# A change to a kernel

A Trainium2 kernel in raw Bass. Each change is traced through the code before it is run; then its result is given, and at the end why.

## The inputs

From the reference program:

~~~python
D_MODEL = 1024
BATCH = 1
SEQ = 512
DEPTH = 1
N_META = 16
BLOCK = 128
META_PAD = BLOCK - N_META
HEAD_DIM = 64
SB_HEADS = (D_MODEL // 2) // HEAD_DIM
RWKV_HEADS = (D_MODEL // 2) // HEAD_DIM
SB_WIDTH = SB_HEADS * HEAD_DIM
RWKV_WIDTH = RWKV_HEADS * HEAD_DIM
MIX_WIDTH = SB_WIDTH + RWKV_WIDTH
D_FF = 2816
W_LORA = 32
A_LORA = 32
G_LORA = 96
N_RWKV_COLS = 3 * RWKV_WIDTH + W_LORA + A_LORA + G_LORA
IN_COLS = 3 * SB_WIDTH + N_RWKV_COLS
RMS_EPS = 1e-6
LNX_EPS = 64e-5
GRID_W = 64
A_HEADS = 4
B_HEADS = 8
NA_ROWS_MAX = 8
NA_COLS = 16
C_HEADS = 8
C_KV_HEADS = 2
WINDOW = 128
T5_BUCKETS = 32
T5_MAX_DIST = 128
N_BRANCH = 3
BRANCH_W = 512
A_COLS = 3 * A_HEADS * 2 * HEAD_DIM
B_COLS = 3 * B_HEADS * HEAD_DIM
C_COLS = (C_HEADS + 2 * C_KV_HEADS) * HEAD_DIM
IN_COLS_2 = A_COLS + B_COLS + C_COLS
EPS = 1e-6
NEG = -1e30
_drawn_inputs = setup_inputs
def setup_inputs(seed=0):
    out = dict(first_inputs(seed))
    for name, value in second_inputs(seed + 1).items():
        if name != "x":
            out[name + "_2"] = value
    return out
def setup_inputs(seed=0):
    import zlib
    import numpy as np
    out = dict(_drawn_inputs(seed))
    spreads = {}
    factors = {'ffn1_norm': 4.651,
     'mix_norm': 2.909,
     'rwkv_w_up': 3.522,
     'rwkv_k_k': 20.167,
     'rwkv_k_a': 2.77,
     'rwkv_lnx_w': 21.291,
     'rwkv_lnx_b': 21.362,
     'ffn2_norm': 6.824,
     'lambda_q2_2': 4.614,
     'lambda_k2_2': 175.288,
     'subln_gain_2': 2.885,
     'sink_logits_2': 66.333,
     'norm_ffn2_2': 3.049}
    for name, (base, spread) in spreads.items():
        noise = np.random.default_rng([zlib.crc32(name.encode()), seed]).standard_normal(out[name].shape)
        drawn = base * np.exp(spread * noise) if base else spread * noise
        out[name] = __import__('jax').numpy.asarray(drawn.astype(out[name].dtype))
    for name, factor in factors.items():
        out[name] = (out[name] * factor).astype(out[name].dtype)
    return out
~~~

## The kernel

This version passes the check below. Parts that the changes do not touch are left out, as marked.

~~~python
import math
from contextlib import ExitStack
import numpy as np
# ... lines 4 to 9 stand in the diff
D = 1024
DT = D // 128
NM, SEQ = 16, 512
L = NM + SEQ
HALF = L // 2
DFF = 2816
FT = DFF // 128
HD = 64
# ... lines 18 to 20 left out
NH = 8
CH = 64
# ... lines 23 to 28 stand in the diff
def _vec_columns():
    at = 0
    for name, n in [("ffn1_norm", 8), ("mix_norm", 8), ("ffn2_norm", 8), ("final_norm", 8),
# ... lines 32 to 38 left out
NVEC = _vec_columns()
# ... lines 40 to 45 left out
C_COLMASK = C_RESET + L
NCONST = C_COLMASK + SEQ
# ... lines 48 to 84 left out
class Counter:
    def __init__(self, sem):
        self.sem, self.value = sem, 0
    def add(self, n):
        self.value += n
        return (self, self.value)
class Queue:
    def __init__(self, sem):
        self.counter, self.steps = Counter(sem), []
    def do(self, issue, *after):
        mark = self.counter.add(1)
        self.steps.append((after, issue, mark[0].sem, 1))
        return mark
    def dma(self, counter, issue, *after):
        mark = counter.add(16)
        self.steps.append((after, issue, counter.sem, 16))
        return mark
    def wait(self, *after):
        self.steps.append((after, None, None, 0))
    def last(self):
        return (self.counter, self.counter.value)
    def emit(self, eng):
        seen = {}
        for after, issue, sem, n in self.steps:
            for mark in after:
                if mark is None or mark[1] == 0:
                    continue
                counter, value = mark
                if seen.get(id(counter), 0) < value:
                    eng.wait_ge(counter.sem, value)
# ... lines 115 to 193 stand in the diff
            block.sync(lambda eng: sync.emit(eng))
            block.gpsimd(lambda eng: pool.emit(eng))
# ... lines 196 to 198 left out
        def pcols(pair, R, lo=0, hi=128):
            return PS[lo:hi, 2 * pair:2 * pair + 2, 0:HALF] if R is FULL else PS[lo:hi, 2 * pair, 0:SEQ]
        def tcols(t, R):
            return t.rearrange("p (a b) -> p a b", a=2) if R is FULL else t[:, NM:L]
        def spans(pair, R, lo=0, hi=128):
            if R is FULL:
# ... lines 205 to 227 stand in the diff
        loaded = sync.dma(s_load, lambda e: e.dma_start(X[:, :, NM:L], dram["x_real"]))
        for q in compute:
# ... lines 230 to 297 stand in the diff
                    dst[0:n, i, :], PS[0:n, bank, 0:cols], ACT.Copy), mark)
# ... lines 299 to 331 stand in the diff
                ACT.Copy), done, *rfree)
            pairs.give(pair, copied)
            t, tfree = tmp_ring.take()
# ... lines 335 to 337 left out
            mixed = dve.do(lambda e: e.scalar_tensor_tensor(
                out=dst, in0=TMP[0:rows, t, :], scalar=mu, in1=RAW[0:rows, r, 1:L + 1],
                op0=ALU.mult, op1=ALU.add), diff)
            raw_ring.give(r, mixed)
# ... lines 342 to 360 stand in the diff
        sp_free, at_free = [], []
        def stick_breaking(h, sp_free, at_free):
            lo = HD * (h % 2)
# ... lines 364 to 439 left out
        for h in range(NH):
            sp_free, at_free = stick_breaking(h, sp_free, at_free)
# ... lines 442 to 462 stand in the diff
            lora = pool.dma(s_lora, lambda e, q=q, name=name, r0=r0, r1=r1: e.dma_start(
                LORA[r0:r1, q, :], dram[name]), pe.last(), act.last(), dve.last(), pool.last())
        pairs = Ring(4)
# ... lines 466 to 472 left out
            def issue(e):
                for a in range(2):
                    last = e.matmul(PS[:, 2 * pair + a, 0:HALF], lhs, rhs[:, a * HALF:(a + 1) * HALF],
                                    start=True, stop=True)
                return last
            return pair, pe.do(issue, *after, *free)
        done_tile = None
        for c in range(4):
            cols = slice(128 * c, 128 * c + 128)
            pair, u = wide(LORA[0:32, 0, cols], WA[0:32, :], lora, tanh)
            sig = act.do(lambda e, c=c, pair=pair: e.activation(
# ... lines 484 to 521 left out
            done_tile = dve.do(lambda e, c=c: e.tensor_tensor(Rr[:, c, :], Rr[:, c, :], DEC[:, c, :],
                                                              ALU.mult))
        RHO, CHI = Rr, Kk
# ... lines 525 to 544 stand in the diff
        dve.do(lambda e: e.memset(ST[:, 0, :], 0.0))
        pairs = Ring(3)
        singles = Ring(2)
        blocks = [(a, n, [(o, min(CH, n - o)) for o in range(0, n, CH)]) for a, n in TOK]
        state = 0
# ... lines 550 to 556 stand in the diff
                        zeroed, *block_end)
            def scores(left, w, *after):
                pair, free = pairs.take()
# ... lines 560 to 566 left out
            def masked(dst, pair, mask, done):
                m = dve.do(lambda e: e.tensor_tensor(
                    dst[0:n, :, 0:n], ps_wide(pair, n),
                    cst(mask, n, n).unsqueeze(1).broadcast_to([n, 8, n]), ALU.mult), done, *block_end)
                pairs.give(pair, m)
# ... lines 572 to 578 stand in the diff
                cst("rw_first_u", n, n).unsqueeze(1).broadcast_to([n, 8, n]), ALU.mult), nt)
            eye = cst("ident", n, n).unsqueeze(1).broadcast_to([n, 8, n])
            ti = dve.do(lambda e: e.tensor_tensor(TI[0:n, :, 0:n], TI[0:n, :, 0:n], eye, ALU.add), ti)
# ... lines 582 to 591 left out
                def issue(e, src=src, pair=pair):
                    for p in range(4):
                        last = e.transpose(PS[0:n, 2 * pair, 128 * p:128 * p + 128], src[:, p, tok],
                                           cst("ident"))
                    return last
# ... lines 597 to 602 left out
            def issue(e, pair=pair):
                for h in range(NH):
                    last = e.matmul(PS[0:n, 2 * pair, h * HD:(h + 1) * HD], XT[0:n, h, 0:n],
                                    VT[0:n, h * HD:(h + 1) * HD], start=True, stop=True)
                return last
# ... lines 608 to 611 left out
            for b in [x for x in LEVELS if x < n]:
# ... lines 613 to 618 left out
                    def issue(e):
                        for h in range(NH):
                            last = e.matmul(PS[0:n, 2 * pair + h // 4, 128 * (h % 4):128 * (h % 4) + n],
                                            lhs[0:n, h, 0:n], rhs[0:n, h, 0:n], start=True, stop=True)
                        return last
# ... lines 624 to 630 left out
                ti = dve.do(lambda e, pt=pt: e.tensor_tensor(TI[0:n, :, 0:n], TI[0:n, :, 0:n],
# ... lines 632 to 645 left out
                def issue(e, bank=bank, rows=rows, S0=S0, t0=t0, C=C):
                    for p in range(4):
                        last = e.matmul(PS[rows, 6 + bank, 128 * p:128 * p + 128], KAPPA[:, p, t0:t0 + C],
                                        S0[:, 128 * p:128 * p + 128], start=True, stop=True)
                    return last
# ... lines 651 to 655 left out
                def issue(e, bank=bank, rows=rows):
                    for h in range(NH):
                        last = e.matmul(PS[rows, 6 + bank, h * HD:(h + 1) * HD], UI[rows, h, rows],
                                        RS[rows, h * HD:(h + 1) * HD], start=True, stop=True)
                    return last
# ... lines 661 to 698 left out
        for a, n, chunks in blocks:
            state, block_end = rwkv_block(a, n, chunks, state, block_end)
# ... lines 701 to 710 stand in the diff
            pair, s1 = wide(cst("pair_ones"), yt)
            mean = act.do(lambda e, i=i, pair=pair: e.activation(v2(MEAN[:, i, :]), two(pair), ACT.Copy,
                                                                 scale=1.0 / HD), s1, *free)
# ... lines 714 to 724 left out
            t2 = dve.do(lambda e, i=i, c=c: e.scalar_tensor_tensor(
                out=CEN[:, i, :], in0=CEN[:, i, :], scalar=vec("lnx_b", c), in1=BONUS[:, c, :],
                op0=ALU.add, op1=ALU.add), t1)
            pair, gate = wide(LORA[0:96, 2, 128 * c:128 * c + 128], XG[0:96, :], g_in, lora)
            fin = dve.do(lambda e, i=i, yt=yt, pair=pair: e.tensor_tensor(
# ... lines 730 to 765 stand in the diff
        small = pool.dma(s_small, lambda e: e.dma_start(WIN[0:12, :], dram["window_mask"]))
        pair, free = pairs.take()
        pair2, free2 = pairs.take()
        def issue(e, banks=(2 * pair, 2 * pair + 1, 2 * pair2)):
            for i, b in enumerate(banks):
                w = min(512, NREL - 512 * i)
                last = e.matmul(PS[0:12, b, 0:w], TAB[0:32, :], HOT[0:32, 512 * i:512 * i + w],
                                start=True, stop=True)
            return last
        done = pe.do(issue, small, *free, *free2)
        for i, b in enumerate((2 * pair, 2 * pair + 1, 2 * pair2)):
            w = min(512, NREL - 512 * i)
            rows = dve.do(lambda e, i=i, b=b, w=w: e.tensor_copy(
                ROWS[0:12, 0, 512 * i:512 * i + w], PS[0:12, b, 0:w]), done)
        pairs.give(pair, rows)
        pairs.give(pair2, rows)
# ... lines 782 to 796 stand in the diff
        pair, free = pairs.take()
        done = pe.do(lambda e, pair=pair: e.matmul(PS[:, 2 * pair, 0:2], cst("ones", 64), SM[0:64, 0:2],
                                                   start=True, stop=True), l1, l2, *free)
        lam_e = act.do(lambda e, pair=pair: e.activation(SM[:, 2:4], PS[:, 2 * pair, 0:2], ACT.Exp), done)
        pairs.give(pair, lam_e)
        lam = dve.do(lambda e: e.scalar_tensor_tensor(out=SM[:, 4:5], in0=SM[:, 3:4], scalar=-lam_init,
# ... lines 803 to 818 stand in the diff
        wide_ring = Ring(3)
        out_ring = Ring(2)
        p_ring, pt_ring, st_ring = Ring(NP), Ring(2), Ring(4)
        hank_ring, bias_ring = Ring(1), Ring(2)
        def probabilities(q_ap, segments, bias_of, bias_ready, sink=None):
            total = sum(k.shape[1] for k in segments)
# ... lines 825 to 828 left out
            def issue(e):
                at = 0
# ... lines 831 to 859 left out
            def issue(e):
                last = e.transpose(PS[0:NM, 2 * pair + 1, 0:128], P[:, pi, 0:NM], cst("ident"))
                for i in range(n - 1):
                    last = e.transpose(PS[:, 2 * pair, 128 * i:128 * i + 128],
                                       P[:, pi, NM + 128 * i:NM + 128 * i + 128], cst("ident"))
                return last
# ... lines 866 to 886 left out
        s_hank = Counter(sem("s_hank"))
        s_rpb = [Counter(sem(f"s_rpb{i}")) for i in range(2)]
# ... lines 889 to 941 left out
        for h in range(NH):
# ... lines 943 to 957 left out
            for i in range(4):
                q0 = NM + 128 * i
                _, first, last, total = where[i]
# ... lines 961 to 969 left out
                p, s, r, inv, _, used = probabilities(q_ap, ks, bt[:, 0:total], [c1, c2],
                                                      sink=SINK[:, h:h + 1])
                scaled = dve.do(lambda e, p=p, r=r, total=total: e.tensor_scalar(
                    P[:, p, 0:total], P[:, p, 0:total], r, None, ALU.mult), inv)
# ... lines 974 to 987 stand in the diff
            pair, free = pairs.take()
            done = pe.do(lambda e, t=t, pair=pair: e.matmul(PS[:, 2 * pair, 0:SEQ], cst("ones"), TMP[:, t, 0:SEQ],
# ... lines 990 to 993 left out
            rec = dve.do(lambda e, t=t: e.reciprocal(TMP[:, t, 0:SEQ], TMP[:, t, 0:SEQ]), root)
            yn = dve.do(lambda e, h=h, t=t: e.scalar_tensor_tensor(
# ... lines 996 to 1036 stand in the diff
    return np.ascontiguousarray(w.reshape(k // 128, 128, m // width, width).transpose(2, 1, 0, 3)
                                .reshape(m // width, 128, k // 128 * width))
# ... lines 1039 to 1044 left out
def layout(i):
# ... lines 1046 to 1060 left out
    mu = i["rwkv_mu"][0]
# ... lines 1062 to 1073 left out
    for n in ("1", "2"):
        w = i[f"w_ffn{n}_in_2"][0]
        a[f"ffn{n}_gate_2"], a[f"ffn{n}_up_2"] = tiles_of(w[:, :DFF]), tiles_of(w[:, DFF:])
# ... lines 1077 to 1083 stand in the diff
        a[n + "_q"], a[n + "_k"] = tiles_of(w[:, at:at + 512]), tiles_of(w[:, at + 512:at + 1024])
        a[n + "_v"] = moving_tiles(w[:, at + 1024:at + 1536])
    a["c_q"] = tiles_of(w[:, 3072:3584])
    k0, k1 = w[:, 3584:3648], w[:, 3648:3712]
    a["c_k"] = tiles_of(np.concatenate([k0, k0, k1, k1], axis=1))
    a["c_v"] = tiles_of(w[:, 3712:3840])
    a["t5_table_2"] = i["t5_table_2"]
    a["sinks"] = i["sink_logits_2"][0]
    a["w_gate_2"] = np.concatenate([tiles_of(x) for x in i["w_gate_2"][0]])
    a["w_branch_2"] = np.concatenate([tiles_of(x) for x in i["w_branch_2"][0]])
    rpb = np.pad(i["natten_rpb_2"][0], ((0, 0), (0, 0), (48, 49)))
    rows = np.stack([rpb[:, :, 63 - c:127 - c] for c in range(64)], axis=1)
# ... lines 1096 to 1098 left out
def kernel(**inputs):
# ... lines 1100 to 1103 left out
    dram = {k: nc.dram_tensor(f"in_{k}", v.shape, F32, kind="ExternalInput").ap() for k, v in arrays.items()}
# ... lines 1105 to 1109 left out
~~~

## The check

Each version is built for the chip and then run in the instruction-level simulator with its race detector on. The run must end, and the outputs must be finite and agree with the reference within bounds. A version can fail by a data race, a semaphore race, a deadlock, NaN or inf, wrong values, a read of memory that it has not written, or a refusal by the build. The simulator fills memory that was never written with NaN and refuses most reads of bytes that still belong to an earlier tile. The race detector takes semaphore waits and drains, with what follows from them, as order. Queue order serves between TensorE's matmuls and transposes, except in the row-tile case below; on another engine it does not order a compute instruction's write after an earlier compute instruction's read, whatever the distance. It also counts as data races, when nothing orders them, two engines on one PSUM bank and 32-partition quadrant, reads included; two matmuls from different row tiles of one tiling mode into one bank and quadrant; and two Pool instructions in which different Q7 cores both read or both write the same 16 partitions, the cores being counted from each operand's start partition. A wait on an engine's compute instruction covers its earlier compute instructions. Most reads of SBUF or PSUM bytes last written under another tensor's name are refused, padding included.

## Change 1, to the kernel above

~~~diff
--- before.py
+++ after.py
@@ -4,6 +4,7 @@
 import concourse.bass as bass
 from concourse import mybir
 F32 = mybir.dt.float32
+F32R = mybir.dt.float32r
 ALU = mybir.AluOpType
 ACT = mybir.ActivationFunctionType
 AX = mybir.AxisListType
@@ -23,6 +24,7 @@
 WINDOW = 128
 TOK = [(0, NM)] + [(NM + 128 * i, 128) for i in range(SEQ // 128)]
 FULL, REAL = "all tokens", "real tokens"
+NR, NSPLIT = 4, 3
 SLOT = 1024
 NREL = L + SEQ - 1
 VECS = {}
@@ -115,79 +117,127 @@
                     seen[id(counter)] = value
             if issue is not None:
                 issue(eng).then_inc(sem, n)
+class Real:
+    def __init__(self, t):
+        self.t = t
+    def __getitem__(self, at):
+        return self.t[at[0], at[1].start - NM:at[1].stop - NM]
+def weight_plan(dram):
+    plan = []
+    def some(name, n):
+        for i in range(n):
+            plan.append(((name, i), dram[name][i]))
+    def swiglu(gate, up, down):
+        for m in range(FT):
+            plan.append(((gate, m), dram[gate][m]))
+            plan.append(((up, m), dram[up][m]))
+        for m in range(DT):
+            for a in range(0, DFF, SLOT):
+                plan.append(((down, m, a), dram[down][m][:, a:min(a + SLOT, DFF)]))
+    swiglu("ffn1_gate", "ffn1_up", "ffn1_down")
+    for name, n in (("in_q", 4), ("in_k", 4), ("in_v", 4), ("in_rkv", 12), ("in_wag", 2), ("w_out", DT)):
+        some(name, n)
+    swiglu("ffn2_gate", "ffn2_up", "ffn2_down")
+    swiglu("ffn1_gate_2", "ffn1_up_2", "ffn1_down_2")
+    for name, n in (("a_q", 4), ("a_k", 4), ("a_v", 4), ("b_q", 4), ("b_k", 4), ("b_v", 4),
+                    ("c_q", 4), ("c_k", 2), ("c_v", 1)):
+        some(name, n)
+    for m in range(DT):
+        for b in range(3):
+            plan.append((("w_gate_2", b * DT + m), dram["w_gate_2"][b * DT + m]))
+            plan.append((("w_branch_2", b * DT + m), dram["w_branch_2"][b * DT + m]))
+    some("w_out_2", DT)
+    swiglu("ffn2_gate_2", "ffn2_up_2", "ffn2_down_2")
+    return plan
 class Ring:
     def __init__(self, n):
         self.n, self.next, self.free = n, 0, [()] * n
     def take(self):
         i = self.next
         self.next = (i + 1) % self.n
-        return i, self.free[i]
+        free, self.free[i] = self.free[i], None
+        assert free is not None, "taken twice"
+        return i, free
     def give(self, i, *marks):
         self.free[i] = marks
 def build(nc, dram, out, stop=None):
     ctx = ExitStack()
     with ctx:
-        def sb(name, shape):
-            return ctx.enter_context(nc.sbuf_tensor(name, shape, F32))
         def sem(name):
             return ctx.enter_context(nc.semaphore(name))
-        NS = 9
-        X = sb("X", [128, DT, L])
-        N = sb("N", [128, DT, L])
-        W = sb("W", [128, NS, SLOT])
-        CST = sb("CST", [128, NCONST])
-        VEC = sb("VEC", [128, NVEC])
-        RT = sb("RT", [128, L])
-        TMP = sb("TMP", [128, 3, L])
-        SM = sb("SM", [128, 64])
-        ENDS = sb("ENDS", [128, 4, 1 + SEQ // CH])
-        EPSV = sb("EPSV", [128, 2])
-        ARENA_COLS = 29800
-        AR = sb("AR", [128, ARENA_COLS])
+        base = -(-nc.sbuf_base // 32) * 32
+        total_cols = (nc.sbuf_usable_end - base) // 4
+        at_col = [0]
+        names = set()
+        def arena(name, *shape, dtype=F32):
+            n = int(np.prod(shape))
+            at = at_col[0]
+            at_col[0] += -(-n // 8) * 8
+            assert at_col[0] <= total_cols, (name, at_col[0], total_cols)
+            while name in names:
+                name += "_"
+            names.add(name)
+            t = nc.alloc_sbuf_tensor_at(name, [128, *shape], dtype, offset=base + 4 * at)
+            return t[tuple(slice(None) for _ in range(len(shape) + 1))]
+        X = arena("X", DT, L)
+        WR = arena("WR", NR, SLOT)
+        WH = arena("WH", NSPLIT, SLOT, dtype=F32R)
+        WL = arena("WL", NSPLIT, SLOT, dtype=F32R)
+        CST = arena("CST", NCONST)
+        VEC = arena("VEC", NVEC)
+        RT = arena("RT", L)
+        TMP = arena("TMP", 4, L)
+        SM = arena("SM", 64)
+        ENDS = arena("ENDS", 4, 1 + SEQ // CH)
+        EPSV = arena("EPSV", 2)
+        AT_N = at_col[0]
+        NH_ = arena("NHI", DT, L, dtype=F32R)
+        NL_ = arena("NLO", DT, L, dtype=F32R)
+        AT_ARENA = at_col[0]
         PS = ctx.enter_context(nc.psum_tensor("PS", [128, 8, 512], F32))
         bias_rows = nc.dram_tensor("bias_rows", [2, 12, NREL], F32).ap()
         pe, act, dve, pool, sync = (Queue(sem(n)) for n in
                                     ("s_pe", "s_act", "s_dve", "s_pool", "s_sync"))
         compute = [pe, act, dve, pool]
-        slot_counter = [Counter(sem(f"s_w{i}")) for i in range(NS)]
+        slot_counter = [Counter(sem(f"s_w{i}")) for i in range(NR)]
         s_load = Counter(sem("s_load"))
         s_small = Counter(sem("s_small"))
         s_rows = Counter(sem("s_rows"))
         s_out = Counter(sem("s_out"))
-        arena_at = [0]
-        def arena(*shape):
-            n = int(np.prod(shape))
-            at = arena_at[0]
-            arena_at[0] += n
-            assert arena_at[0] <= ARENA_COLS, arena_at[0]
-            v = AR[:, at:at + n]
-            if len(shape) == 2:
-                v = v.rearrange("p (a b) -> p a b", a=shape[0])
-            if len(shape) == 3:
-                v = v.rearrange("p (a b c) -> p a b c", a=shape[0], b=shape[1])
-            return v
         def phase():
             marks = [q.last() for q in compute]
             for q in compute:
                 q.wait(*marks)
-            arena_at[0] = 0
+            at_col[0] = AT_ARENA
         def cst(name, rows=128, cols=128):
             return CST[0:rows, CONSTS[name]:CONSTS[name] + cols]
         def vec(name, i=0, lo=0, hi=128):
             return VEC[lo:hi, VECS[name] + i:VECS[name] + i + 1]
-        units, unit_done = [], []
-        def weight(view):
-            i = len(units)
-            units.append(view)
-            counter = slot_counter[i % NS]
-            return W[:, i % NS, 0:view.shape[1]], counter.add(16)
+        plan = weight_plan(dram)
+        unit_done, split_done = [], []
+        def split(hi, lo, src, *after):
+            rounded = act.do(lambda e: e.activation(hi, src, ACT.Copy), *after)
+            return dve.do(lambda e: e.tensor_tensor(lo, src, hi.bitcast(F32), ALU.subtract), rounded)
+        def split_unit(i):
+            w = plan[i][1].shape[1]
+            arrived = slot_counter[i % NR].add(16)
+            free = unit_done[i - NSPLIT] if i >= NSPLIT else None
+            split_done.append(split(WH[:, i % NSPLIT, 0:w], WL[:, i % NSPLIT, 0:w], WR[:, i % NR, 0:w],
+                                    arrived, free))
+        def weight(name):
+            i = len(unit_done)
+            assert plan[i][0] == name, (plan[i][0], name)
+            while len(split_done) < min(i + NSPLIT, len(plan)):
+                split_unit(len(split_done))
+            w = plan[i][1].shape[1]
+            return WH[:, i % NSPLIT, 0:w], WL[:, i % NSPLIT, 0:w], split_done[i]
         def weight_used(mark):
             unit_done.append(mark)
         def finish():
-            for i, view in enumerate(units):
-                after = (unit_done[i - NS],) if i >= NS else ()
-                sync.dma(Counter(slot_counter[i % NS].sem), lambda e, i=i, view=view: e.dma_start(
-                    W[:, i % NS, 0:view.shape[1]], view), *after)
+            for i, (_, view) in enumerate(plan[:len(split_done)]):
+                after = (split_done[i - NR],) if i >= NR else ()
+                sync.dma(Counter(slot_counter[i % NR].sem), lambda e, i=i, view=view: e.dma_start(
+                    WR[:, i % NR, 0:view.shape[1]], view), *after)
             stored = sync.dma(s_out, lambda e: e.dma_start(out, X[:, :, NM:L]), *[q.last() for q in compute])
             sync.wait(stored, (s_rows, s_rows.value))
             block = ctx.enter_context(nc.Block())
@@ -205,23 +255,32 @@
                 return [(PS[lo:hi, 2 * pair + a, 0:HALF], a * HALF, (a + 1) * HALF) for a in range(2)]
             return [(PS[lo:hi, 2 * pair, 0:SEQ], NM, L)]
         pairs = Ring(4)
-        def product(parts, src, R, ready=(), rows=128, keep_weights=False):
+        def three(e, out, left, right, start, stop):
+            e.matmul(out, left[0], right[0], start=start, stop=False)
+            e.matmul(out, left[0], right[1], start=False, stop=False)
+            return e.matmul(out, left[1], right[0], start=False, stop=stop)
+        def product(parts, src, R, ready=None):
             pair, free = pairs.take()
-            kt, total = 0, sum(v.shape[1] // rows for v in parts)
+            kt, total = 0, sum(n for _, n in parts)
             mark = None
-            for v in parts:
-                w, arrived = weight(v)
-                n = v.shape[1] // rows
-                def issue(e, w=w, n=n, kt=kt):
+            for name, n in parts:
+                wh, wl, halves = weight(name)
+                waits = [halves, *free] + [ready(k) for k in range(kt, kt + n) if ready]
+                def issue(e, wh=wh, wl=wl, n=n, kt=kt):
                     for k in range(n):
-                        for bank, a, b in spans(pair, R, 0, rows):
-                            last = e.matmul(bank, w[:, k * rows:(k + 1) * rows], src(kt + k)[:, a:b],
-                                            start=(kt + k == 0), stop=(kt + k == total - 1))
+                        hi, lo = src(kt + k)
+                        cols = slice(k * 128, k * 128 + 128)
+                        first, end = kt + k == 0, kt + k == total - 1
+                        for w, x in ((wh, hi), (wh, lo), (wl, hi)):
+                            for bank, a, b in spans(pair, R):
+                                last = e.matmul(bank, w[:, cols], x[:, a:b], start=(first and w is wh and x is hi),
+                                                stop=(end and w is wl))
                     return last
-                mark = pe.do(issue, arrived, *free, *ready)
+                mark = pe.do(issue, *waits)
                 weight_used(mark)
                 kt += n
             return pair, mark
+        NORM = lambda k: (NH_[:, k, :], NL_[:, k, :])
         sync.dma(s_load, lambda e: e.dma_start(CST[:, :], dram["consts"]))
         sync.dma(s_load, lambda e: e.dma_start(VEC[:, :], dram["vecs"]))
         sync.dma(s_load, lambda e: e.dma_start(X[:, :, 0:NM], dram["meta_1"]))
@@ -230,68 +289,84 @@
             q.wait(loaded)
         dve.do(lambda e: e.memset(EPSV[:, 0:1], EPS))
         eps_set = dve.do(lambda e: e.memset(EPSV[:, 1:2], LNX_EPS))
-        tmp_ring = Ring(3)
-        def norm(gain, R, dst, after=()):
+        tmp_ring = Ring(4)
+        def norm_stats(R):
             pair, free = pairs.take()
             for k in range(DT):
                 t, tfree = tmp_ring.take()
                 squared = act.do(lambda e, k=k, t=t: e.activation(
-                    tcols(TMP[:, t, :], R), tcols(X[:, k, :], R), ACT.Square), *tfree, *after)
+                    tcols(TMP[:, t, :], R), tcols(X[:, k, :], R), ACT.Square), *tfree)
                 def issue(e, k=k, t=t):
                     for bank, a, b in spans(pair, R):
                         last = e.matmul(bank, cst("ones"), TMP[:, t, a:b], start=(k == 0), stop=(k == DT - 1))
                     return last
                 summed = pe.do(issue, squared, *free)
                 tmp_ring.give(t, summed)
-            rooted = act.do(lambda e: e.activation(tcols(RT[:, :], R), pcols(pair, R), ACT.Sqrt,
-                                                   bias=EPSV[:, 0:1], scale=1.0 / D), summed, eps_set, *after)
+            rooted = act.do(lambda e: e.activation(tcols(RT, R), pcols(pair, R), ACT.Sqrt,
+                                                   bias=EPSV[:, 0:1], scale=1.0 / D), summed, eps_set)
             pairs.give(pair, rooted)
-            inverted = dve.do(lambda e: e.reciprocal(tcols(RT[:, :], R), tcols(RT[:, :], R)), rooted)
+            return dve.do(lambda e: e.reciprocal(tcols(RT, R), tcols(RT, R)), rooted)
+        def normed(gain, k, R, dst, inverted):
+            return dve.do(lambda e: e.scalar_tensor_tensor(
+                out=tcols(dst, R), in0=tcols(X[:, k, :], R), scalar=vec(gain, k), in1=tcols(RT, R),
+                op0=ALU.mult, op1=ALU.mult), inverted)
+        def norm_halves(gain, R, inverted):
             marks = []
             for k in range(DT):
-                marks.append(dve.do(lambda e, k=k: e.scalar_tensor_tensor(
-                    out=tcols(dst[:, k, :], R), in0=tcols(X[:, k, :], R), scalar=vec(gain, k),
-                    in1=tcols(RT[:, :], R), op0=ALU.mult, op1=ALU.mult), inverted))
+                t, tfree = tmp_ring.take()
+                n = dve.do(lambda e, k=k, t=t: e.scalar_tensor_tensor(
+                    out=tcols(TMP[:, t, :], R), in0=tcols(X[:, k, :], R), scalar=vec(gain, k),
+                    in1=tcols(RT, R), op0=ALU.mult, op1=ALU.mult), inverted, *tfree)
+                marks.append(split(tcols(NH_[:, k, :], R), tcols(NL_[:, k, :], R), tcols(TMP[:, t, :], R), n))
+                tmp_ring.give(t, marks[-1])
             return marks
+        def norm_in_place(gain, R):
+            inverted = norm_stats(R)
+            for k in range(DT):
+                normed(gain, k, R, X[:, k, :], inverted)
         def swiglu(gain, R, w_gate, w_up, w_down):
             phase()
-            H = arena(FT, L)
-            normed = norm(gain, R, N)
+            HH, HL = arena("HH", FT, L, dtype=F32R), arena("HL", FT, L, dtype=F32R)
+            n = norm_halves(gain, R, norm_stats(R))
             made = []
             for m in range(FT):
-                gate, gate_done = product([w_gate[m]], lambda k: N[:, k, :], R, [normed[-1]])
-                up, up_done = product([w_up[m]], lambda k: N[:, k, :], R)
+                gate, gate_done = product([((w_gate, m), DT)], NORM, R, lambda k: n[k])
+                up, up_done = product([((w_up, m), DT)], NORM, R)
                 t, tfree = tmp_ring.take()
-                silu = act.do(lambda e, t=t, gate=gate: e.activation(
-                    tcols(TMP[:, t, :], R), pcols(gate, R), ACT.Silu), gate_done, *tfree)
+                tt = tcols(TMP[:, t, :], R)
+                silu = act.do(lambda e, tt=tt, gate=gate: e.activation(tt, pcols(gate, R), ACT.Silu),
+                              gate_done, *tfree)
                 pairs.give(gate, silu)
-                h = dve.do(lambda e, m=m, t=t, up=up: e.tensor_tensor(
-                    tcols(H[:, m, :], R), tcols(TMP[:, t, :], R), pcols(up, R), ALU.mult), silu, up_done)
+                h = dve.do(lambda e, tt=tt, up=up: e.tensor_tensor(tt, tt, pcols(up, R), ALU.mult),
+                           silu, up_done)
                 pairs.give(up, h)
-                tmp_ring.give(t, h)
-                made.append(h)
+                halves = split(tcols(HH[:, m, :], R), tcols(HL[:, m, :], R), tt, h)
+                tmp_ring.give(t, halves)
+                made.append(halves)
             for m in range(DT):
-                down, done = product([w_down[m][:, a:min(a + SLOT, DFF)] for a in range(0, DFF, SLOT)],
-                                     lambda k: H[:, k, :], R, [made[-1]])
+                down, done = product([((w_down, m, a), (min(a + SLOT, DFF) - a) // 128)
+                                      for a in range(0, DFF, SLOT)],
+                                     lambda k: (HH[:, k, :], HL[:, k, :]), R, lambda k: made[k])
                 added = dve.do(lambda e, m=m, down=down: e.scalar_tensor_tensor(
                     out=tcols(X[:, m, :], R), in0=pcols(down, R), scalar=0.5, in1=tcols(X[:, m, :], R),
                     op0=ALU.mult, op1=ALU.add), done)
                 pairs.give(down, added)
-        def token_major(w_units, dst, cols, ready, scale_cols=512):
+        def token_major(name, dst, cols):
             per = SLOT // cols
             taken = [pairs.take() for _ in range(3)]
             banks = [2 * taken[i // 2][0] + i % 2 for i in range(5)]
-            for u, view in enumerate(w_units):
-                w, arrived = weight(view)
-                def issue(e, u=u, w=w):
+            for u in range(DT // per):
+                wh, wl, halves = weight((name, u))
+                def issue(e, u=u, wh=wh, wl=wl):
                     for k in range(per):
+                        kt = u * per + k
+                        c = slice(k * cols, (k + 1) * cols)
                         for (a, n), bank in zip(TOK, banks):
-                            kt = u * per + k
-                            last = e.matmul(PS[0:n, bank, 0:cols], N[:, kt, a:a + n],
-                                            w[:, k * cols:(k + 1) * cols],
-                                            start=(kt == 0), stop=(kt == DT - 1))
+                            last = three(e, PS[:, bank, 0:cols],
+                                         (NH_[:, kt, a:a + 128], NL_[:, kt, a:a + 128]),
+                                         (wh[:, c], wl[:, c]), kt == 0, kt == DT - 1)
                     return last
-                mark = pe.do(issue, arrived, ready, *[x for _, free in taken for x in free])
+                mark = pe.do(issue, halves, *[x for _, free in taken for x in free])
                 weight_used(mark)
             for i, ((a, n), bank) in enumerate(zip(TOK, banks)):
                 copied = act.do(lambda e, i=i, n=n, bank=bank: e.activation(
@@ -299,33 +374,33 @@
             for p, _ in taken:
                 pairs.give(p, copied)
             return copied
-        def feature_major(views, dst, first, ready, scale=1.0, R=FULL):
-            for i, view in enumerate(views):
-                pair, done = product([view], lambda k: N[:, k, :], R, [ready])
+        def feature_major(name, tiles, dst, first, scale=1.0):
+            for i in range(tiles):
+                pair, done = product([((name, i), DT)], NORM, FULL)
                 copied = act.do(lambda e, i=i, pair=pair: e.activation(
-                    tcols(dst[:, first + i, :], R), pcols(pair, R), ACT.Copy, scale=scale), done)
+                    tcols(dst[:, first + i, :], FULL), pcols(pair, FULL), ACT.Copy, scale=scale), done)
                 pairs.give(pair, copied)
             return copied
-        swiglu("ffn1_norm", FULL, dram["ffn1_gate"], dram["ffn1_up"], dram["ffn1_down"])
+        swiglu("ffn1_norm", FULL, "ffn1_gate", "ffn1_up", "ffn1_down")
         if stop == "ffn1":
             return finish()
         phase()
-        Y = arena(DT, L)
-        keep = arena_at[0]
-        QK = arena(8, L)
-        V = arena(5, 512)
-        RKV = arena(12, L)
-        WA = arena(L)
-        XG = arena(L)
-        RAW = arena(2, L + 1)
-        n_ready = norm("mix_norm", FULL, N)[-1]
-        feature_major(dram["in_q"], QK, 0, n_ready, scale=HD ** -0.5)
-        qk_ready = feature_major(dram["in_k"], QK, 4, n_ready)
-        v_ready = token_major(dram["in_v"], V, 512, n_ready)
+        Y = arena("Y", DT, L)
+        keep = at_col[0]
+        QK = arena("QK", 8, L)
+        V = arena("V", 5, 512)
+        RKV = arena("RKV", 12, L)
+        WA = arena("WA", L)
+        XG = arena("XG", L)
+        RAW = arena("RAW", 2, L + 1)
+        pe.wait(norm_halves("mix_norm", FULL, norm_stats(FULL))[-1])
+        feature_major("in_q", 4, QK, 0, scale=HD ** -0.5)
+        feature_major("in_k", 4, QK, 4)
+        token_major("in_v", V, 512)
         raw_ring = Ring(2)
         raw_zeroed = dve.do(lambda e: e.memset(RAW[:, :, 0:1], 0.0))
-        def shifted(view, rows, mu, dst):
-            pair, done = product([view], lambda k: N[:, k, :], FULL, [n_ready], rows=rows)
+        def shifted(name, rows, mu, dst):
+            pair, done = product([(name, DT)], NORM, FULL)
             r, rfree = raw_ring.take()
             copied = act.do(lambda e: e.activation(
                 RAW[0:rows, r, 1:L + 1].rearrange("p (a b) -> p a b", a=2), pcols(pair, FULL, 0, rows),
@@ -342,19 +417,22 @@
             tmp_ring.give(t, mixed)
             return mixed
         for i in range(12):
-            shifted(dram["in_rkv"][i], 128, vec("mu", i), RKV[:, i, :])
-        shifted(dram["in_wa"], 64, vec("mu_wa", 0, 0, 64), WA[0:64, :])
-        mixed = shifted(dram["in_g"], 96, vec("mu_g", 0, 0, 96), XG[0:96, :])
+            shifted(("in_rkv", i), 128, vec("mu", i), RKV[:, i, :])
+        shifted(("in_wag", 0), 64, vec("mu_wa", 0, 0, 64), WA[0:64, :])
+        mixed = shifted(("in_wag", 1), 96, vec("mu_g", 0, 0, 96), XG[0:96, :])
+        after_xg = at_col[0]
         if stop == "proj":
             return finish()
         phase()
-        arena_at[0] = keep + 8 * L + 5 * 512 + 12 * L + 2 * L
-        SP = arena(5, SEQ)
-        SPM = arena(NM)
-        AT = arena(5, SEQ)
-        ATM = arena(NM)
-        ABS = arena(2, SEQ)
-        LN = arena(2, SEQ)
+        at_col[0] = AT_N
+        SP = arena("SP", 5, SEQ)
+        SPM = arena("SPM", NM)
+        AT = arena("AT", 5, SEQ)
+        ATM = arena("ATM", NM)
+        assert at_col[0] <= AT_ARENA
+        at_col[0] = after_xg
+        ABS = arena("ABS", 2, SEQ)
+        LN = arena("LN", 2, SEQ)
         banks = Ring(8)
         ABSR, LNR = Ring(2), Ring(2)
         tiles = [(0, NM, 0, NM)] + [(j, n, max(a, NM), L - max(a, NM)) for j, (a, n) in enumerate(TOK)]
@@ -442,21 +520,23 @@
         if stop == "sb":
             return finish()
         phase()
-        arena_at[0] = keep
-        KAPPA = arena(4, L)
-        BETA = arena(4, L)
-        LORA = arena(3, 512)
-        NT = arena(8, 128)
-        assert arena_at[0] <= keep + 8 * L + 5 * 512
-        arena_at[0] = keep + 8 * L + 5 * 512
-        RKV = arena(12, L)
-        WA = arena(L)
-        XG = arena(L)
-        after_xg = arena_at[0]
-        BONUS = arena(4, L)
-        after_bonus = arena_at[0]
-        DEC = arena(4, L)
-        T = arena(6, L)
+        at_col[0] = keep
+        KAPPA = arena("KAPPA", 4, L)
+        BETA = arena("BETA", 4, L)
+        LORA = arena("LORA", 3, 512)
+        NT = arena("NT", 8, 128)
+        assert at_col[0] <= keep + 8 * L + 5 * 512
+        at_col[0] = keep + 8 * L + 5 * 512
+        RKV = arena("RKV", 12, L)
+        WA = arena("WA", L)
+        XG = arena("XG", L)
+        after_xg = at_col[0]
+        BONUS = arena("BONUS", 4, L)
+        after_bonus = at_col[0]
+        at_col[0] = AT_N
+        DEC = arena("DEC", 4, L)
+        T = arena("T", 6, L)
+        assert at_col[0] <= AT_ARENA
         Rr, Kk, Vv = RKV[:, 0:4, :], RKV[:, 4:8, :], RKV[:, 8:12, :]
         s_lora = s_small
         for q, (name, r0, r1) in enumerate([("w_up", 0, 32), ("a_up", 32, 64), ("g_up", 0, 96)]):
@@ -525,20 +605,19 @@
         if stop == "rwprep":
             return finish()
         phase()
-        arena_at[0] = after_bonus
-        PADS = arena(24, 128)
-        PAD = PADS.rearrange("p (w a e) n -> p w a e n", w=3, a=4)
-        TI = arena(8, 128)
-        NF = N[:, :, :].rearrange("p a b -> p (a b)")
-        UI, PM, XT, LT = (NF[:, 1024 * i:1024 * i + 1024].rearrange("p (h n) -> p h n", n=128)
-                          for i in range(4))
-        BM, XM = (arena(8, 128), arena(8, 128))
-        BT, CT, VT = (arena(512) for _ in range(3))
+        at_col[0] = AT_N
+        PADS = arena("PADS", 16, 128)
+        PAD = PADS.rearrange("p (w a e) n -> p w a e n", w=2, a=4)
+        TI, UI, PM, XT, LT, XM = (arena(x, 8, 128) for x in ("TI", "UI", "PM", "XT", "LT", "XM"))
+        assert at_col[0] <= AT_ARENA
+        at_col[0] = after_bonus
+        BM = arena("BM", 8, 128)
+        BT, CT, VT = (arena(x, 512) for x in ("BT", "CT", "VT"))
         VH = WA[:, 0:512]
-        RS = arena(512)
-        SA = arena(512)
+        RS = arena("RS", 512)
+        SA = arena("SA", 512)
         ST = TMP[:, 0:2, 0:512]
-        STT = arena(512)
+        STT = TMP[:, 3, 0:512]
         PC = TMP[:, 2, 0:512].rearrange("p (a n) -> p a n", a=4)
         ps_wide = lambda pair, n: PS[0:n, 2 * pair:2 * pair + 2, :].rearrange("p a (b n) -> p (a b) n", b=4)[:, :, 0:n]
         zeroed = pool.do(lambda e: e.memset(PADS[:, :, :], 0.0))
@@ -550,7 +629,7 @@
         block_end = ()
         def rwkv_block(a, n, chunks, state, block_end):
             tok = slice(a, a + n)
-            for w, src in enumerate((KAPPA, RHO, BETA)):
+            for w, src in enumerate((KAPPA, RHO)):
                 for e2 in range(2):
                     padded = pool.do(lambda e, w=w, src=src, e2=e2: e.tensor_copy(
                         PAD[64 * e2:64 * e2 + 64, w, :, e2, 0:n], src[64 * e2:64 * e2 + 64, :, tok]),
@@ -572,7 +651,14 @@
                 return m
             pair, done = scores(BETA, 0, padded)
             nt = masked(NT, pair, "rw_neg_strict", done)
-            pair, done = scores(KAPPA, 2)
+            pair, free = pairs.take()
+            def issue_first(e, pair=pair):
+                for h in range(NH):
+                    last = e.matmul(PS[0:n, 2 * pair + h // 4, 128 * (h % 4):128 * (h % 4) + n],
+                                    PAD[:, 0, h // 2, h % 2, 0:n], BETA[:, h // 2, tok],
+                                    start=True, stop=True)
+                return last
+            done = pe.do(issue_first, padded, *free)
             ti = masked(TI, pair, "rw_first_t", done)
             ui = dve.do(lambda e: e.tensor_tensor(
                 UI[0:n, :, 0:n], NT[0:n, :, 0:n],
@@ -701,10 +787,11 @@
         if stop == "rwkv":
             return finish()
         phase()
-        arena_at[0] = after_bonus
-        CEN, SQ2, MEAN = arena(2, L), arena(2, L), arena(2, L)
+        at_col[0] = after_bonus
+        CEN, SQ2, MEAN = (arena(x, 2, L) for x in ("CEN", "SQ2", "MEAN"))
         pairs = Ring(4)
         r3 = Ring(2)
+        y_halves = [split(NH_[:, c, :], NL_[:, c, :], Y[:, c, :]) for c in range(4)] + [None] * 4
         for c in range(4):
             i, free = r3.take()
             yt = Y[:, 4 + c, :]
@@ -730,36 +817,37 @@
                 v2(yt), v2(CEN[:, i, :]), two(pair), ALU.mult), t2, gate)
             pairs.give(pair, fin)
             r3.give(i, fin)
+            y_halves[4 + c] = split(NH_[:, 4 + c, :], NL_[:, 4 + c, :], Y[:, 4 + c, :], fin)
         for m in range(DT):
-            pair, done = product([dram["w_out"][m]], lambda k: Y[:, k, :], FULL, [fin])
+            pair, done = product([(("w_out", m), DT)], NORM, FULL, lambda k: y_halves[k])
             added = dve.do(lambda e, m=m, pair=pair: e.tensor_tensor(
                 v2(X[:, m, :]), two(pair), v2(X[:, m, :]), ALU.add), done)
             pairs.give(pair, added)
         if stop == "mix1":
             return finish()
-        swiglu("ffn2_norm", FULL, dram["ffn2_gate"], dram["ffn2_up"], dram["ffn2_down"])
+        swiglu("ffn2_norm", FULL, "ffn2_gate", "ffn2_up", "ffn2_down")
         phase()
-        normed = norm("final_norm", REAL, X)
+        norm_in_place("final_norm", REAL)
         met = pool.dma(s_small, lambda e: e.dma_start(X[:, :, 0:NM], dram["meta_2"]),
                        pe.last(), act.last(), dve.last())
         for q in compute:
             q.wait(met)
         if stop == "block1":
             return finish()
-        swiglu("norm_ffn1_2", FULL, dram["ffn1_gate_2"], dram["ffn1_up_2"], dram["ffn1_down_2"])
+        swiglu("norm_ffn1_2", FULL, "ffn1_gate_2", "ffn1_up_2", "ffn1_down_2")
         if stop == "ffn1_2":
             return finish()
         phase()
-        QK2 = arena(22, L)
-        VA = arena(5, 512)
-        VB = arena(5, 512)
-        VC = arena(5, 128)
-        after_v = arena_at[0]
-        n_ready = norm("norm_mix_2", FULL, N)[-1]
-        ROWS = arena(2, NREL)
-        HOT = arena(NREL)
-        TAB = arena(12)
-        WIN = arena(NREL)
+        QK2 = arena("QK2", 22, L)
+        VA = arena("VA", 5, 512)
+        VB = arena("VB", 5, 512)
+        VC = arena("VC", 5, 128)
+        after_v = at_col[0]
+        pe.wait(norm_halves("norm_mix_2", FULL, norm_stats(FULL))[-1])
+        ROWS = arena("ROWS", 2, NREL)
+        HOT = arena("HOT", NREL)
+        TAB = arena("TAB", 12)
+        WIN = arena("WIN", NREL)
         free_now = [q.last() for q in compute]
         pool.dma(s_small, lambda e: e.dma_start(HOT[0:32, :], dram["bucket_onehot"]), *free_now)
         pool.dma(s_small, lambda e: e.dma_start(TAB[0:32, :], dram["t5_table_2"]))
@@ -782,15 +870,13 @@
         rows = dve.do(lambda e: e.tensor_tensor(ROWS[0:12, 1, :], ROWS[0:12, 0, :], WIN[0:12, :], ALU.add), rows)
         rows_out = pool.dma(s_rows, lambda e: e.dma_start(
             bias_rows.rearrange("w h n -> h w n"), ROWS[0:12, :, :]), rows)
-        feature_major(dram["a_q"], QK2, 0, n_ready, scale=HD ** -0.5)
-        feature_major(dram["a_k"], QK2, 4, n_ready)
-        token_major(dram["a_v"], VA, 512, n_ready)
-        feature_major(dram["b_q"], QK2, 8, n_ready, scale=HD ** -0.5)
-        feature_major(dram["b_k"], QK2, 12, n_ready)
-        token_major(dram["b_v"], VB, 512, n_ready)
-        feature_major(dram["c_q"], QK2, 16, n_ready, scale=HD ** -0.5)
-        feature_major(dram["c_k"], QK2, 20, n_ready)
-        token_major(dram["c_v"], VC, 128, n_ready)
+        for x, at, v in (("a", 0, VA), ("b", 8, VB)):
+            feature_major(x + "_q", 4, QK2, at, scale=HD ** -0.5)
+            feature_major(x + "_k", 4, QK2, at + 4)
+            token_major(x + "_v", v, 512)
+        feature_major("c_q", 4, QK2, 16, scale=HD ** -0.5)
+        feature_major("c_k", 2, QK2, 20)
+        token_major("c_v", VC, 128)
         lam_init = 0.8 - 0.6 * math.exp(-0.3 * 0)
         l1 = dve.do(lambda e: e.tensor_tensor(SM[0:64, 0:1], vec("lq1", 0, 0, 64), vec("lk1", 0, 0, 64), ALU.mult))
         l2 = dve.do(lambda e: e.tensor_tensor(SM[0:64, 1:2], vec("lq2", 0, 0, 64), vec("lk2", 0, 0, 64), ALU.mult))
@@ -803,16 +889,16 @@
                                                       in1=SM[:, 2:3], op0=ALU.add, op1=ALU.subtract), lam_e)
         gain08 = dve.do(lambda e: e.tensor_scalar(SM[:, 5:6], vec("subln"), 1.0 - lam_init, None, ALU.mult))
         phase()
-        arena_at[0] = after_v
-        Y2 = arena(8, SEQ)
-        Y2C = arena(4, SEQ)
+        at_col[0] = after_v
+        Y2 = arena("Y2", 12, SEQ)
+        at_col[0] = AT_N
         NP = 3
-        P = arena(NP, L)
-        PT = arena(2, 640)
-        HANK = arena(912)
-        BIAS = arena(2, 912)
+        P = arena("P", NP, L)
+        PT = arena("PT", 2, 640)
+        HANK = arena("HANK", 912)
+        BIAS = arena("BIAS", 2, 912)
+        assert at_col[0] <= AT_ARENA
         SINK = SM[:, 8:16]
-        W2 = SM
         sinks = pool.dma(s_small, lambda e: e.dma_start(SINK, bass.AP(tensor=dram["sinks"].tensor, offset=0, ap=[[0, 128], [1, 8]])), rows_out)
         for q in compute:
             q.wait(sinks)
@@ -974,14 +1060,19 @@
                 st_ring.give(s, scaled)
                 weighted_values(p, total, [0] + [1 + x for x in range(first, last + 1)],
                                 lambda t, n, g=g: VC[0:n, t, HD * g:HD * g + HD],
-                                lo, HD, Y2C[lo:lo + HD, h // 2, 128 * i:128 * i + 128], scaled)
+                                lo, HD, Y2[lo:lo + HD, 8 + h // 2, 128 * i:128 * i + 128], scaled)
             bias_ring.give(b, used)
         if stop == "att2":
             return finish()
         phase()
-        MERGED = QK2[:, 0:8, NM:L]
+        YH = arena("YH", 12, SEQ, dtype=F32R)
+        MH, ML = arena("MH", DT, SEQ, dtype=F32R), arena("ML", DT, SEQ, dtype=F32R)
+        assert at_col[0] <= after_v
+        at_col[0] = after_v
+        YL = arena("YL", 12, SEQ, dtype=F32R)
         pairs = Ring(4)
-        yn = None
+        n2 = norm_halves("norm_mix_2", REAL, None)
+        y_halves = [None] * 4 + [split(YH[:, k, :], YL[:, k, :], Y2[:, k, :]) for k in range(4, 12)]
         for h in range(4):
             t, tfree = tmp_ring.take()
             sq = act.do(lambda e, h=h, t=t: e.activation(TMP[:, t, 0:SEQ], Y2[:, h, :], ACT.Square), *tfree)
@@ -996,41 +1087,41 @@
                 out=Y2[:, h, :], in0=Y2[:, h, :], scalar=SM[:, 5:6], in1=TMP[:, t, 0:SEQ],
                 op0=ALU.mult, op1=ALU.mult), rec, gain08)
             tmp_ring.give(t, yn)
+            y_halves[h] = split(YH[:, h, :], YL[:, h, :], Y2[:, h, :], yn)
+        YH4, YL4 = (lambda k: Real(YH[:, k, :])), (lambda k: Real(YL[:, k, :]))
+        merged = []
         for m in range(DT):
+            total = None
             for b in range(3):
-                gate, gate_done = product([dram["w_gate_2"][b * DT + m]], lambda k: N[:, k, :], REAL)
-                src = (lambda k: Y2[:, k, :], lambda k: Y2[:, 4 + k, :], lambda k: Y2C[:, k, :])[b]
-                br, free = pairs.take()
-                w, arrived = weight(dram["w_branch_2"][b * DT + m])
-                def issue(e, w=w, br=br, src=src):
-                    for k in range(4):
-                        last = e.matmul(PS[:, 2 * br, 0:SEQ], w[:, 128 * k:128 * k + 128], src(k),
-                                        start=(k == 0), stop=(k == 3))
-                    return last
-                br_done = pe.do(issue, arrived, yn, *free)
-                weight_used(br_done)
+                gate, gate_done = product([(("w_gate_2", b * DT + m), DT)], NORM, REAL, lambda k: n2[k])
+                br, br_done = product([(("w_branch_2", b * DT + m), 4)],
+                                      lambda k, b=b: (YH4(4 * b + k), YL4(4 * b + k)), REAL,
+                                      lambda k, b=b: y_halves[4 * b + k])
                 t, tfree = tmp_ring.take()
-                sig = act.do(lambda e, t=t, gate=gate: e.activation(TMP[:, t, 0:SEQ], PS[:, 2 * gate, 0:SEQ],
-                                                                    ACT.Sigmoid), gate_done, *tfree)
+                tt = TMP[:, t, 0:SEQ]
+                sig = act.do(lambda e, tt=tt, gate=gate: e.activation(tt, PS[:, 2 * gate, 0:SEQ],
+                                                                      ACT.Sigmoid), gate_done, *tfree)
                 pairs.give(gate, sig)
-                dst = MERGED[:, m, :] if b == 0 else TMP[:, t, 0:SEQ]
-                prod = dve.do(lambda e, t=t, br=br, dst=dst: e.tensor_tensor(
-                    dst, TMP[:, t, 0:SEQ], PS[:, 2 * br, 0:SEQ], ALU.mult), sig, br_done)
+                prod = dve.do(lambda e, tt=tt, br=br: e.tensor_tensor(tt, tt, PS[:, 2 * br, 0:SEQ], ALU.mult),
+                              sig, br_done)
                 pairs.give(br, prod)
                 if b > 0:
-                    prod = dve.do(lambda e, m=m, t=t: e.tensor_tensor(
-                        MERGED[:, m, :], MERGED[:, m, :], TMP[:, t, 0:SEQ], ALU.add), prod)
-                tmp_ring.give(t, prod)
+                    prod = dve.do(lambda e, tt=tt, total=total: e.tensor_tensor(tt, tt, total, ALU.add), prod)
+                    tmp_ring.give(total_at, prod)
+                total, total_at = tt, t
+            merged.append(split(MH[:, m, :], ML[:, m, :], total, prod))
+            tmp_ring.give(total_at, merged[-1])
         for m in range(DT):
-            pair, done = product([dram["w_out_2"][m]], lambda k: QK2[:, k, :], REAL, [prod])
+            pair, done = product([(("w_out_2", m), DT)], lambda k: (Real(MH[:, k, :]), Real(ML[:, k, :])),
+                                 REAL, lambda k: merged[k])
             added = dve.do(lambda e, m=m, pair=pair: e.tensor_tensor(
                 X[:, m, NM:L], PS[:, 2 * pair, 0:SEQ], X[:, m, NM:L], ALU.add), done)
             pairs.give(pair, added)
         if stop == "mix2":
             return finish()
-        swiglu("norm_ffn2_2", REAL, dram["ffn2_gate_2"], dram["ffn2_up_2"], dram["ffn2_down_2"])
+        swiglu("norm_ffn2_2", REAL, "ffn2_gate_2", "ffn2_up_2", "ffn2_down_2")
         phase()
-        normed = norm("final_norm_2", REAL, X)
+        norm_in_place("final_norm_2", REAL)
         finish()
 def tiles_of(w, width=128):
     k, m = w.shape
@@ -1077,7 +1168,8 @@
     w = i["w_in"][0]
     a["in_q"], a["in_k"], a["in_v"] = tiles_of(w[:, :512]), tiles_of(w[:, 512:1024]), moving_tiles(w[:, 1024:1536])
     a["in_rkv"] = tiles_of(w[:, 1536:3072])
-    a["in_wa"], a["in_g"] = tiles_of(w[:, 3072:3136], 64)[0], tiles_of(w[:, 3136:], 96)[0]
+    none = np.zeros((D, 64), np.float32)
+    a["in_wag"] = tiles_of(np.concatenate([w[:, 3072:3136], none, w[:, 3136:], none[:, :32]], axis=1))
     a["w_up"], a["a_up"], a["g_up"] = i["rwkv_w_up"][0], i["rwkv_a_up"][0], i["rwkv_g_up"][0]
     w = i["w_in_2"][0]
     for n, at in (("a", 0), ("b", 1536)):
~~~

### Trace

1. The diff in order.
- It adds the dtype `F32R`, the constants `NR, NSPLIT = 4, 3`, class `Real`, and `weight_plan`. `Ring.take` now asserts that a slot was given back.
- `sb` and the single `AR` tensor go. `arena(name, ...)` now allocates a named tensor per call at a column offset.
- Weights go through `WR` (4 slots), then `WH` and `WL` (3 slots).
- `product`, `token_major` and `swiglu` use three matmuls over halves.
- The stick-breaking, rwkv-preparation, rwkv and attention buffers move over `NHI`/`NLO` at `AT_N`.
- `RKV`, `WA` and `XG` are allocated a second time before the rwkv preparation.
- `BETA` loses its padding; `issue_first` reads it directly.
- The merge uses `YH`, `YL`, `MH`, `ML`. The host packs `in_wag`.

2. Weight ring: can a slot be overwritten early? `split_unit(i)` waits `arrived` and `unit_done[i - NSPLIT]`. At `weight` number 0, splits 0, 1 and 2 are queued with no free mark. At number 1, split 3 waits `unit_done[0]`, already recorded. At number 50, split 52 waits `unit_done[49]`, also recorded. The DVE half waits `rounded`, so it inherits the PE wait. At the end, `min(i + NSPLIT, len(plan))` stops the loop. DMA 4 into `WR` slot 0 waits `split_done[0]`, a DVE mark that follows ACT's read. Slot semaphore 0 reads 16, then 32 only after the wait for 16 was met. Both reuse and semaphore order hold.

3. Deadlock? Every compute wait names a mark made earlier in program order. Weight DMAs stand on the sync queue in plan order, and DMA i needs only split i-4. No cycle appears.

4. Accumulation flags. In `product`, `start` is true only for `w is wh and x is hi` at k=0, once per bank of `spans`; `stop` is true on the `wl` term of the last k. The two FULL halves lie in different banks. In `token_major`, five banks each get start at `kt == 0`, first of `three`. The slices `a:a + 128` run 0:128, 16:144, up to 400:528, all inside L=528. The Trainium skill's PSUM page says that `first_mm` clears a whole bank over the written quadrants; one group per bank keeps that harmless.

5. Norm halves: `TMP` is taken with `tfree`, DVE writes it, ACT rounds it, DVE subtracts, then the slot is given. DVE's mark follows ACT's read. The up product has no `ready`, but PE already waited every `n[k]` for the gate. The REAL norm before the merge gets `inverted` None; `RT` still holds the values from the FULL norm and X is unchanged. This closes.

6. Ring assertion: `token_major` takes three pairs of four and gives all three. The merge takes one TMP slot at b=0; b=1 takes another and gives the first back through `total_at`; after b=2 the last is given with `merged[-1]`. The visible takes balance. The omitted ones cannot be traced.

7. Space. Columns up to the arena, without CST and VEC: 4224 + 4096 + 6144 + 528 + 2112 + 64 + 40 + 8 + 8448 = 25664. The rwkv phase adds `after_bonus` = 4224 + 6784 + 6336 + 1056 + 2112 = 20512, plus BM 1024, BT/CT/VT 1536, RS and SA 1024, giving 24096. Total 49760. The old total without CST and VEC was 4224 + 4224 + 9216 + 528 + 1584 + 64 + 36 + 2 + 29800 = 49678. With `ENDS` and `EPSV` counted as 40 and 8 in both, growth is 72 columns, 288 bytes. `C_RESET`, on which `NCONST` rests, is in omitted lines, so the margin cannot be formed; the old kernel fitted.
The `AT_N` region of 8448 columns holds 5152, 5280, 8192 and 5600 in its four uses, so the asserts pass. `YH`, `MH`, `ML` take 14336 of 17376.

8. Who writes the bytes under each new name? HH and HL are written by `split` before the down product. NHI and NLO are rewritten after each overlay before they are read: by `y_halves` after rwkv, and by `norm_halves` after attention, where REAL reads only `NM:L`. `Y`, `QK`, `V` and `QK2` keep one name from writer to reader.

9. `RKV` differs. The projection phase does `RKV = arena("RKV", 12, L)`, and `shifted(("in_rkv", i), 128, vec("mu", i), RKV[:, i, :])` writes it under the name `RKV`. `WA` and `XG` are written likewise. After stick-breaking come `at_col[0] = keep + 8 * L + 5 * 512` and again `RKV = arena("RKV", 12, L)`. Is it the same tensor? No: `while name in names: name += "_"` turns it into `RKV_`, and `alloc_sbuf_tensor_at` makes a second tensor. The offset is the same: 8L = 4224 and 5*512 = 2560 are multiples of 8, so no rounding shifts it.

10. Does anything write `RKV_`, `WA_` or `XG_` before the first read? The preparation has to consume the projected values. `wide(LORA[0:32, 0, cols], WA[0:32, :], lora, tanh)` takes the new `WA`, whose tanh must come from projected data; `Rr = RKV[:, 0:4, :]` is read in place by `e.tensor_tensor(Rr[:, c, :], Rr[:, c, :], DEC[:, c, :], ALU.mult)`; `XG[0:96, :]` feeds the gate. No printed line copies old to new, and the addresses are meant to carry the data over. The first such read finds bytes last written under `RKV`, `WA` or `XG`. In the old code each arena result was a view of the one tensor `AR`, so the second allocation kept the name. The check refuses most reads of bytes last written under another tensor's name. This is met on every schedule.

11. Remaining places. `in_wag` has 64 + 64 + 96 + 32 = 256 columns, two tiles, whose rows 0:64 and 0:96 match the reads. `issue_first` waits `padded` and reads `BETA` from the earlier phase; its two heads of a pair are separated by the zeroed PAD. `STT` in `TMP` slot 3 is apart from `ST` in slots 0 and 1 and `PC` in slot 2. `Y2` rows 8 to 11 replace `Y2C`, with the branch index `4 * b + k` reaching 11.

12. Weighing. The weight ring, flags and norms close. The space growth of 288 bytes is open but small, and a refusal there would come earlier, at build. The certain finding is the carried-over data read through freshly named tensors `RKV_`, `WA_` and `XG_`. The forecast is that the run stops in the rwkv preparation, on a read of bytes that still belong to another tensor.

Verdict before the run: it reads memory that it has not written, or goes out of bounds (chance of passing: 14 in 100).

### Result

The version read memory that it had not written, or went out of bounds.

~~~text
RuntimeError: Attempt to read data for sbuf tensor WA__82 (id: 39) accessed memory that's potentially conflicting with
  - WA_68 (line 180, 
~~~

## Trying a fix

Steps 9 and 10 found this: the reader `WA__82` is the second `WA`, renamed `WA_`, and the conflicting `WA_68` is the first; the message is cut there. The repair keeps the first `RKV`, `WA` and `XG` and only advances the column pointer past them.

~~~diff
--- before.py
+++ after.py
@@ -527,8 +527,5 @@
         NT = arena("NT", 8, 128)
         assert at_col[0] <= keep + 8 * L + 5 * 512
-        at_col[0] = keep + 8 * L + 5 * 512
-        RKV = arena("RKV", 12, L)
-        WA = arena("WA", L)
-        XG = arena("XG", L)
+        at_col[0] = keep + 8 * L + 5 * 512 + 14 * L
         after_xg = at_col[0]
         BONUS = arena("BONUS", 4, L)
~~~

Writer and reader now share one tensor for all three buffers. The pointer lands 14 * 528 = 7392 columns on, exactly where the second `XG` ended, so `BONUS` and the space total stay put. The remaining risk is a read in left-out lines of bytes that a fresh buffer did not write, which the single `AR` or `N` used to hide; the printed rwkv, merge and attention reads show none, so a pass is more likely than not. Chance of passing: 66 in 100.

The patched version passed the check.

The run confirms that the shared names satisfy the check and that no second fault was hidden behind the refusal; the patched version was not run on a chip. The patch only quiets the check: addresses and instructions stay the same. It gives up no overlap and no part of the change, but writes the size as `14 * L`. The `RKV` and `XG` parts were not tested alone, and no further printed place needs mending.

## Why change 1 failed

The deciding rule comes from the check's text: most reads of bytes last written under another tensor's name are refused. Before the change each `arena` result was a view of the one tensor `AR`, so the second allocation kept the name.

By the code, the old and new tensors share their bytes, `phase()` orders the uses, and the printed buffers in between avoid them. A chip would read the right data: only the checker objects.

The trace in hindsight. The trace reached the real cause, and steps 9 and 10 decided it. The message confirms the case of `WA_`; for `RKV_` and `XG_` no run shows it separately.

The recount agrees: 25664 and 24096 columns sum to 49760, against 49678 before, or 49688 with `ENDS` and `EPSV` counted as 40 and 8, a growth of 72 columns.

Step 10 rested partly on left-out lines, since the tanh that reads `WA_` is not printed. Step 6 left the omitted ring takes open, and step 7 left the space margin open. The failing run got past the build, so both the ring assertion and the space limit are settled for that version. The patched version, which passed, keeps the same offsets.

To carry over. When views of one arena tensor become separately named tensors, look for each buffer that is allocated again over the same bytes in order to carry data across a phase. For most reads, its reader needs the handle under which those bytes were last written, or the bytes must first be written under the new name, because this check ties bytes to the name that wrote them.
